# A change to a kernel

A Trainium2 kernel in raw Bass. Each change is traced through the code before it is run; then its result is given, and at the end why.

## The inputs

From the reference program:

~~~python
D_MODEL = 1024
BATCH = 1
SEQ = 256
DEPTH = 2
CHUNK = 64
Q_BLOCK = 128
N_MIXERS = 2
N_RET_LAYERS = (DEPTH + 1) // 2
N_DIFF_LAYERS = DEPTH // 2
MIX_WIDTH = D_MODEL
MEM_LEN = 256
MEM_HEADS = 4
MEM_HEAD_DIM = 64
MEM_WIDTH = MEM_HEADS * MEM_HEAD_DIM
MAIN_WIDTH = MIX_WIDTH - MEM_WIDTH
RET_HEADS = 6
RET_V_DIM = MAIN_WIDTH // RET_HEADS
RET_QK_DIM = RET_V_DIM // 2
DIFF_HEADS = 6
DIFF_HEAD_DIM = MAIN_WIDTH // (2 * DIFF_HEADS)
DIFF_V_DIM = 2 * DIFF_HEAD_DIM
IN_WIDTH = 3 * MAIN_WIDTH + MEM_WIDTH
FFN_DIM = -(-8 * D_MODEL // (3 * 256)) * 256
EPS = 1e-6
DEPTH_2 = 1
HEAD_DIM = 64
SSD_HEADS = 16
SSD_GROUPS = 2
SSD_STATE = 128
SSD_CONV = 4
SSD_CHUNK = 128
SSD_WIDTH = SSD_HEADS * HEAD_DIM
SSD_BC_WIDTH = SSD_GROUPS * SSD_STATE
SSD_XBC_WIDTH = SSD_WIDTH + 2 * SSD_BC_WIDTH
FOX_HEADS = 16
FOX_WIDTH = FOX_HEADS * HEAD_DIM
MIX_WIDTH_2 = SSD_WIDTH + FOX_WIDTH
D_FF = 2816
FFN_CONV = 3
NORM_EPS = 1e-6
Z_END = SSD_WIDTH
XBC_END = Z_END + SSD_XBC_WIDTH
def setup_inputs(seed=0):
    out = dict(first_inputs(seed))
    for name, value in second_inputs(seed + 1).items():
        if name != "x":
            out[name + "_2"] = value
    return out
def setup_inputs(seed=0):
    import zlib
    import numpy as np
    out = dict(_drawn_inputs(seed))
    spreads = {}
    factors = {'mem_norm_w': 8.0,
     'mem_q_norm_w': 8.0,
     'mem_k_norm_w': 8.0,
     'ret_gn_w': 3.983,
     'diff_q_norm_w': 5.045,
     'diff_k_norm_w': 5.384,
     'diff_lambda_q2': 8.0,
     'diff_subln_w': 5.259,
     'norm_mix_w_2': 4.131,
     'ssd_conv_b_2': 14.709,
     'ssd_norm_w_2': 24.561,
     'fox_q_norm_w_2': 22.566,
     'fox_k_norm_w_2': 8.0,
     'norm_ffn_w_2': 5.796,
     'ffn_conv_b_2': 6.099,
     'ssd_d_2': 64.0}
    for name, (base, spread) in spreads.items():
        noise = np.random.default_rng([zlib.crc32(name.encode()), seed]).standard_normal(out[name].shape)
        drawn = base * np.exp(spread * noise) if base else spread * noise
        out[name] = jnp.asarray(drawn.astype(out[name].dtype))
    for name, factor in factors.items():
        out[name] = (out[name] * factor).astype(out[name].dtype)
    return out
~~~

## The kernel

This version passes the check below. Parts that the changes do not touch are left out, as marked.

~~~python
import math
from contextlib import ExitStack
import numpy as np
import concourse.bass as bass
from concourse import mybir
P = 128
T = 256
DM = 1024
KT = DM // P
FF = 2816
FT = FF // P
RING = 4
AHEAD = 3
EPS = 1e-6
MASKED = 1e30
LAMBDA_INIT = 0.8 - 0.6 * math.exp(-0.3)
RET_HEADS = DIFF_HEADS = 6
SSD_HEADS = 16
PHASES = [("kv", 8, [8], 4),
          ("in0", 20, [8], 20), ("oa0", 8, [4], 8), ("ob0", 8, [4], 8), ("up0", 44, [8], 4), ("down0", 24, [8, 8, 6], 12),
          ("in1", 20, [8], 20), ("oa1", 8, [4], 8), ("ob1", 8, [4], 8), ("up1", 44, [8], 4), ("down1", 24, [8, 8, 6], 12),
          ("in2", 45, [8], 45), ("oa2", 8, [8], 8), ("ob2", 8, [8], 8), ("up2", 44, [8], 4), ("down2", 24, [8, 8, 6], 12)]
OUT_INPUTS = {"oa0": [6, 7, 0, 1], "ob0": [2, 3, 4, 5], "oa1": [6, 7, 0, 1], "ob1": [2, 3, 4, 5],
              "oa2": list(range(8)), "ob2": list(range(8, 16))}
# ... lines 25 to 32 left out
          ("skip", 8), ("ssdn", 8), ("foxq", 1), ("foxk", 1), ("conv3", 132), ("conv3b", 44), ("eps", 4)]
PCOL, _at = {}, 0
for _n, _w in PARAMS:
    PCOL[_n] = _at
# ... lines 37 to 43 stand in the diff
    _at += _w
NCONST = _at
def constants():
    c = np.zeros((P, NCONST), np.float32)
    def put(name, a):
        c[:, CCOL[name]:CCOL[name] + a.shape[1]] = a
    put("ident", np.eye(P))
    put("ones1024", np.full((P, P), 1 / 1024))
    put("ones512", np.full((P, P), 1 / 512))
    i, j = np.arange(T)[:, None], np.arange(T)[None, :]
    dist = np.where(j // 64 <= i // 64, np.abs(i - j), MASKED)
    causal = np.where(j <= i, 0, -MASKED)[:P, :P]
    put("dist", np.concatenate([dist[:P, :P], dist[P:]], 1))
    put("distT", np.concatenate([dist.T[:P], dist.T[P:, P:]], 1))
    put("causal", causal)
    put("means64", np.tile(np.kron(np.eye(2), np.full((64, 1), 1 / 64)), 16))
    put("means128", np.full((P, 32), 1 / 128))
    spread = np.zeros((32, P))
    for half in range(2):
        spread[half, 64 * half:64 * half + 64] = -1
        spread[2 + half, 64 * half:64 * half + 64] = 1
# ... lines 65 to 75 stand in the diff
            self.wide = [2]
        else:
            self.wide = [c for c, t in enumerate(ORDER.get(name, [])) if t in BY_TOKEN[name] and t % 2 == 0]
        self.name, self.n, self.blocks, self.ring0, self.out0 = name, n, blocks, ring0, out0
# ... lines 80 to 85 left out
        self.name_halves = name in HALVES
        self.inputs = OUT_INPUTS.get(name, list(range(sum(blocks))))
    def tile(self, i, c):
        g = self.ring0 + c
        return g % RING, g + self.body * i
    def out(self, i, c):
        return self.out0 + c // self.per - sum(w < c for w in self.wide) + self.body_outs * i
    def by_token(self, c):
# ... lines 94 to 99 stand in the diff
    def bank(self, i, c):
        return (self.out(i if type(i) is int else 0, c) - self.out0 + self.shift) % self.banks
    def freed(self, i, c):
        return self.freed_out(self.out(i, c)) if type(i) is int else self.out(i, c) - self.banks + 1
    def freed_out(self, n):
        b = self.bank_of[n]
        return max((m + 1 for m in range(n) if self.bank_of[m] == b), default=0)
def phases():
    at, out, all_, widths, bank_of = 0, 0, {}, [], []
    for name, n, blocks, body in PHASES:
        p = all_[name] = Phase(name, n, blocks, body, at, out)
        p.bank_of = bank_of
        p.shift = (bank_of[-1] + 1) % p.banks if bank_of else 0
        bank_of += [(j + p.shift) % p.banks for j in range(p.outs)]
        at, out = at + n, out + p.outs
        widths += [b * P for b in blocks] * (n // p.per)
    return all_, widths
def plans():
    plan = {0: [[] for _ in range(28)], 1: [[] for _ in range(28)], 2: [[] for _ in range(61)]}
    def at(layer, slot, kind, *key):
        plan[layer][slot].append((kind, *key))
    def norm(layer, slot, tile, soon=False):
# ... lines 122 to 125 left out
        plan[layer][slot + 2].insert(0, ("spread_soon" if soon else "spread", tile))
# ... lines 127 to 130 left out
    def unit(layer, slot, kind, h, maps=1):
# ... lines 132 to 157 left out
    for j, slot in enumerate((10, 12, 14)):
# ... lines 159 to 174 left out
    for t, slot in ((18, 2), (0, 3), (6, 5), (2, 7), (8, 9), (4, 13), (10, 15)):
        norm(1, slot, t)
    norm(1, 16, 6 + 64, True)
    for t, slot in ((8 + 64, 20), (10 + 64, 23)):
# ... lines 179 to 188 left out
    for h, slots in enumerate(((9, 10, 11, 12), (11, 12, 13, 14), (13, 14, 15, 18), (15, 16, 17, 19),
                               (18, 19, 20, 21), (20, 21, 22, 23))):
        first, soft, turned, last = slots
        at(1, last, "values", "diff", h)
# ... lines 193 to 197 left out
        else:
            for m in range(2):
                plan[1][soft].insert(0, ("softmax", "diff", h, 1 - m))
            at(1, turned, "weights", "diff", h)
    at(1, 18, "mix_high", 0)
    for h, slot in enumerate((9, 11, 13, 15, 18)):
# ... lines 204 to 210 left out
    for k, slot, low in ((2, 24, "mix_low"), (4, 26, "mix_low")):
        at(1, slot, "mix_high", k)
        at(1, slot, low, k)
    for t in range(8):
        at(2, 3 + t, "turn", 8 + t)
        at(2, 4 + t, "turn_copy", 8 + t)
# ... lines 217 to 223 stand in the diff
    for p in range(8):
        a = 18 + 2 * p
        at(2, max(a + 3, 22), "ssd_gate", p)
# ... lines 227 to 234 stand in the diff
        a = 21 + 6 * j
        norm(2, a + 2, 20 + 2 * j)
        norm(2, a + 4, 28 + 2 * j)
# ... lines 238 to 250 left out
    for g, slot in ((0, 29), (1, 40)):
# ... lines 252 to 256 left out
def program(nc, x_in, mem_in, params_in, consts_in, w, small_rows, out):
# ... lines 258 to 263 left out
    MUL, ADD, SUB = ALU.mult, ALU.add, ALU.subtract
    ds = bass.ds
    with ExitStack() as ctx:
        def sb(name, cols, dt=f32):
            return ctx.enter_context(nc.sbuf_tensor(name, [P, cols], dt))
        def sem(name):
            return ctx.enter_context(nc.semaphore(name))
        ring_raw = sb("ring_raw", RING * DM)
        ring_parts = sb("ring_parts", 2 * RING * DM, f32r)
        act_parts = sb("act_parts", 2 * FT * T, f32r)
# ... lines 274 to 285 left out
        small = scratch[0:80, :]
        gsum, gsq = sqsum, logs
        cb = u[:, 16 * T:19 * T]
# ... lines 289 to 294 left out
        tmp = sb("tmp", 3072)
# ... lines 296 to 298 left out
        bank = [ctx.enter_context(nc.psum_tensor(f"bank{b}", [P, 512], f32)) for b in range(2)]
# ... lines 300 to 312 left out
        tok_neg, tok_dt = tmp[:, 768:800], tmp[:, 800:832]
# ... lines 314 to 317 left out
        def ssd_w(h):
            return ssd_pair(h // 2)[:, (h % 2) * 384:(h % 2) * 384 + 384]
        def ssd_pair(p):
            room, a = ((tmp, 1920), (con, CCOL["dist"]), (u, 33 * T))[p % 3]
            return room[:, a:a + 768]
# ... lines 323 to 335 left out
        out_ready = sem("out_ready")
# ... lines 337 to 352 left out
        x_first, low_copied, gate_summed, silu_scaled = sem("x_first"), sem("low_copied"), sem("gate_summed"), sem("silu_scaled")
# ... lines 354 to 362 left out
        mix_hi, mix_lo = sem("mix_hi"), sem("mix_lo")
        pair_hi, pair_lo = sem("pair_hi"), sem("pair_lo")
        sloped = sem("sloped")
# ... lines 366 to 372 stand in the diff
        vals_hi = sem("values_hi")
        diff_out = sem("diff_out")
        fx_s, fx_m, fx_e, fx_r, fx_n, fx_t, fx_pt, fx_o, fx_out = (
            sem(f"fox_{s}") for s in ("s", "m", "e", "r", "n", "t", "pt", "o", "out"))
        exact = sem("exact")
        rows_stored = sem("rows_stored")
# ... lines 379 to 385 stand in the diff
        block = ctx.enter_context(nc.Block())
        def tile(buf, k, width=T):
            return buf[:, ds(k * T, width)]
# ... lines 389 to 401 left out
        def cmat(name, width=P):
            return con[:, CCOL[name]:CCOL[name] + width]
        def eps(which, rows=P):
# ... lines 405 to 407 left out
        def both(m):
            return m[:, :].unsqueeze(1).to_broadcast([P, 2, P])
        def tok(buf, c0, width, tt):
            return buf[:, tt * DM + c0:tt * DM + c0 + width]
        NORMS = [("mem", "kv", act_parts), ("attn0", "in0", xw_parts), ("ffn0", "up0", xw_parts),
                 ("attn1", "in1", xw_parts), ("ffn1", "up1", xw_parts), ("mix2", "in2", xw_parts),
# ... lines 414 to 416 left out
        SPEC = {(0, 20): ("means64", 1.0, 0, "memk0", 0), (0, 24): ("means64", 1.0, 0, "memk1", 0),
# ... lines 418 to 446 left out
        for layer in range(3):
# ... lines 448 to 480 left out
        def arrived(eng, layer, t):
# ... lines 482 to 486 left out
            elif layer == 0 and 20 <= t < 28:
                i, c = divmod((t | 1) - 20, 4)
                eng.wait_ge(out_ready, PH["kv"].out(i, c) + 1)
            elif layer == 2 and 8 <= t < 20:
                eng.wait_ge(conv_silu, t - 8 + 1)
            else:
                order = ORDER[f"in{layer}"]
                last = order.index(t)
                eng.wait_ge(out_ready, PH[f"in{layer}"].out(0, last) + 1)
# ... lines 496 to 536 left out
        def _(sp):
# ... lines 538 to 579 left out
            def store_rows():
                sp.wait_ge(dve_small, 7)
                for n, row in enumerate((0, 64)):
                    sp.dma_start(small_rows[16 * n:16 * n + 16, :], small[row:row + 16, 0:T]).then_inc(rows_stored, 16)
# ... lines 584 to 588 left out
                if p >= 3:
                    sp.wait_ge(ss_y, p - 2)
                load_rows(ssd_rows(p), 2 * p, ssd_loaded[p % 3])
            def load_fox(p):
# ... lines 593 to 599 stand in the diff
                if name in ("in2", "oa2"):
                    for c in range(n):
                        slot = c + (PH["in2"].n if name == "oa2" else 0)
                        if slot == 22:
                            store_rows()
                        load(ph, 0, c, n)
                        for p in SSD_LOADS.get(slot, ()):
# ... lines 607 to 621 left out
            last = PH["down2"]
            for m in range(KT):
                sp.wait_ge(out_ready, last.out0 + m + 1)
# ... lines 625 to 627 left out
        def _(pe):
            mm = nc.tensor.matmul
            def products(ps, a, parts, t, start, stop, halves=False, low_first=False):
                w_hi, w_lo = ring_hi[:, a:a + P], ring_lo[:, a:a + P]
                if halves and low_first:
                    mm(ps[:, 0:T], w_lo, high(parts, t), start=False, stop=False)
                    return mm(ps[:, 0:2 * T], w_hi, tile(parts, 2 * t, 2 * T), start=False, stop=stop)
                if halves:
                    mm(ps[:, 0:2 * T], w_hi, tile(parts, 2 * t, 2 * T), start=start, stop=False)
                else:
                    mm(ps[:, 0:T], w_hi, high(parts, t), start=start, stop=False)
                    mm(ps[:, 0:T], w_hi, low(parts, t), start=False, stop=False)
                return mm(ps[:, 0:T], w_lo, high(parts, t), start=False, stop=stop)
            def project(ph, i, c, parts, ready, halfway=None):
# ... lines 642 to 647 left out
                if part == 0 and c - 1 not in ph.wide:
                    freed = ph.freed(i, c)
                    if not (type(freed) is int and freed <= 0):
                        pe.wait_ge(out_ready, freed)
# ... lines 652 to 668 left out
                for k in range(ph.blocks[part]):
# ... lines 670 to 675 left out
                    a = slot * DM + k * P
                    end = part == ph.per - 1 and k == ph.blocks[part] - 1
                    last = products(bank[b], a, parts, t, kk == 0, end, ph.halves(i, c), k % 2 == 1)
                last.then_inc(tile_done, 1)
            def project_first_two(ph, parts, ready):
                for part in range(2):
                    for c in range(2):
                        pe.wait_ge(lo_done if part else first_lo, c + 1)
                        b = bank[ph.bank(0, c)]
                        for t in range(4 * part, 4 * part + 4):
                            if c == 0:
                                ready(t)
                            last = products(b, c * DM + t * P, parts, t, t == 0, t == KT - 1)
                        if part:
                            last.then_inc(tile_done, 1)
            def project_group(layer):
                ph = PH[f"ob{layer}"]
                ks = len(ph.inputs)
                for c in range(ph.n):
                    slot, g = ph.tile(0, c)
                    pe.wait_ge(lo_done, g + 1)
                    cuts = (0, ks // 2, ks) if c == 0 and ph.group > 1 else (0, ks)
                    for k0, k1 in zip(cuts, cuts[1:]):
                        for j in range(ph.group):
                            m = ph.group * c + j
                            n = ph.out0 + m
                            b = bank[ph.bank_of[n]]
                            if k0 == 0:
                                pe.wait_ge(out_ready, ph.freed_out(n))
                            for k in range(k0, k1):
# ... lines 706 to 712 stand in the diff
                if q == 0:
                    pe.wait_ge(ones_loaded, 16)
                pe.wait_ge(ss_done, KT * (q + 1))
                if q == 0:
                    mm(bank[7][:, 0:T], cmat("ones1024"), sqsum, start=True, stop=False)
                    pe.wait_ge(sq_done, KT)
                    for r in (KT - 2, KT - 1):
                        last = mm(bank[7][:, 0:T], cmat("ones1024"), two(sq, r % 2), start=False, stop=r == KT - 1)
                    last.then_inc(ms_done, 1)
                    return
                mm(bank[7][:, 0:T], cmat("ones1024"), sqsum, start=True, stop=True).then_inc(ms_done, 1)
            def root_by_token(q):
                pe.wait_ge(rstd_done, q + 1)
                for tt in range(2):
                    last = nc.tensor.transpose(bank[5][:, 16 * tt:16 * tt + 16], rstd[0:16, tt * P:(tt + 1) * P],
# ... lines 728 to 783 left out
            def spread(layer, t):
# ... lines 785 to 793 left out
            def heads_turn(layer, t, n):
# ... lines 795 to 800 left out
                if (layer, t) == (2, 20):
                    pe.wait_ge(act_small, 5)
# ... lines 803 to 809 left out
            def group_norm(layer, g):
                pe.wait_ge(gs_sum, 4 * g + 4)
                bank4_free()
                mm(bank[4][:, 0:T], cmat("ones512"), gsum, start=True, stop=True).then_inc(np_ms, 1)
# ... lines 814 to 918 left out
            def values(layer, kind, h):
# ... lines 920 to 950 left out
            def small_turn(layer, _):
                pe.wait_ge(cb_done, 2)
# ... lines 953 to 959 left out
            def ssd_out(layer, p):
                pe.wait_ge(ss_p, p + 1)
                pe.wait_ge(ss_x, p // 4 + 1)
                if p == 0:
                    pe.wait_ge(cb_done, 2)
# ... lines 965 to 1008 left out
        def _(act):
# ... lines 1010 to 1027 left out
            def stream_hi(q, m, src):
                name, _, parts = NORMS[q]
# ... lines 1030 to 1041 left out
            def inverse_root(q):
                act.wait_ge(ms_done, q + 1)
                A(logs, bank[7][:, 0:T], ACT.Ln, bias=eps(0)).then_inc(ln_done, 1)
                act.wait_ge(ln_done, q + 1)
                if q:
                    act.wait_ge(out_ready, PH[NORMS[q][1]].out0)
                A(rstd[:, :], logs, ACT.Exp, scale=-0.5).then_inc(root_done, 1)
# ... lines 1049 to 1071 left out
            def into_stream(q):
                def after(ph, i, c):
                    if c % ph.per == ph.per - 1:
                        n = ph.out(i, c)
                        act.wait_ge(out_ready, n + 1)
                        stream(q, n - ph.out0, x)
                return after
            def group_into_stream(layer, q):
                ph = PH[f"ob{layer}"]
                for c in range(ph.n):
                    split_hi(ph, 0, c)
                    for j in range(ph.group):
                        m = ph.group * c + j
                        act.wait_ge(out_ready, ph.out0 + m + 1)
                        stream(q, m, x)
            def ffn_split(p, h, f):
                act.wait_ge(prod_done, p + 1)
                A(high(act_parts, f), two(prod, h), ACT.Copy).then_inc(ffn_hi, 1)
# ... lines 1090 to 1093 left out
            def copy_low(layer, ph, i, c):
                act.wait_ge(tile_done, ph.tile(i, c)[1] + 1)
                if not (type(i) is int and c < 2):
                    act.wait_ge(out_ready, ph.out(i, c) - 1)
                A(two(low_half, c % 2), bank[ph.bank(i, c)][:, T:2 * T], ACT.Copy).then_inc(low_copied, 1)
            def swiglu(layer):
                def after(ph, i, c):
# ... lines 1101 to 1103 left out
                    if c % 2 == 0:
                        if not (type(i) is int and c == 0):
                            ffn_split(p - 1, 1 - h, 2 * i + h - 1)
                        act.wait_ge(out_ready, ph.out(i, c) + 1)
                        silu_gate(p, h, two(gate, h))
                return after
            def last_tap(n, taps, j, n_conv, b):
                act.wait_ge(out_ready, n + 1)
# ... lines 1112 to 1114 left out
                A(two(tap_a, b), halo[:, b * 264 + 4:b * 264 + 260], ACT.Identity,
                  scale=pcol(wname, j * taps + taps - 1), bias=pcol(bname, j)).then_inc(conv_a, 1)
# ... lines 1117 to 1150 left out
            def roots(n, y, scale, e, means):
                A(y, means, ACT.Ln, scale=scale, bias=eps(e)).then_inc(np_ln, 1)
                act.wait_ge(np_ln, n + 1)
                A(y, y, ACT.Exp, scale=-0.5).then_inc(np_rt, 1)
            def norm(layer, t):
                _, scale, e, _, _ = SPEC[layer, t]
# ... lines 1157 to 1173 left out
            def decays(layer, h):
                act.wait_ge(con_loaded, 16)
                A(u[:, DECAY + h * 384:DECAY + (h + 1) * 384], cmat("distT", 384), ACT.Exp, scale=LG[h]).then_inc(r_dec, 1)
# ... lines 1177 to 1208 left out
            def softmax(layer, kind, h, m):
# ... lines 1210 to 1214 left out
                for it, (a, width) in enumerate([(0, P), (P, T)]):
                    last = A(p[:, a:a + width], p[:, a:a + width], ACT.Copy, scale=rrow[:, c0 + it:c0 + it + 1])
                last.then_inc(sm_d, 1)
            def values(layer, kind, h):
# ... lines 1219 to 1225 left out
                A(high(act_parts, t - 12), bank[6][:, 0:T], ACT.Copy).then_inc(vals_hi, 1)
            def mix(layer, k):
                t = mixed_tile(act, layer, k)
                A(high(act_parts, k), tile(u, t), ACT.Copy).then_inc(mix_hi, 1)
            def mix_high(layer, k):
                t = mixed_tile(act, layer, k)
                A(pair_of(act_parts, k, 0), pair_tiles(u, t), ACT.Copy).then_inc(pair_hi, 1)
            def c_times_b(layer, _):
                act.wait_ge(cb_ps, 2)
                for g in range(2):
                    A(cb[:, g * 384:(g + 1) * 384], bank[4 + g][:, 0:384], ACT.Copy).then_inc(cb_done, 1)
            def small_steps(layer, s):
                z, neg = small[:, 0:T], small[:, T:2 * T]
                if s == 1:
                    act.wait_ge(dve_small, 2)
                    A(neg, neg, ACT.Exp).then_inc(act_small, 1)
                    act.wait_ge(act_small, 1)
                    A(neg, neg, ACT.Ln, bias=eps(3, 80)).then_inc(act_small, 1)
                    A(lam[0:16, 5:6], pcol("a_log", 0, 16), ACT.Exp).then_inc(act_small, 1)
            def small_tok(layer, _):
# ... lines 1246 to 1254 stand in the diff
                    for it, (a, width) in enumerate([(0, P), (P, T)]):
                        c = 2 * n + it
                        s = fox_p(n)[:, a:a + width]
                        last = A(s, s, ACT.Exp, bias=negmax[:, c:c + 1], scale=-1.0, accum_out=rowsum[:, c:c + 1])
                    last.then_inc(fx_e, 1)
            def fox_probs(layer, p):
                act.wait_ge(fx_r, p + 1)
                for n in range(2):
                    for it, (a, width) in enumerate([(0, P), (P, T)]):
                        w_ = fox_p(n)[:, a:a + width]
                        last = A(w_, w_, ACT.Copy, scale=rrow[:, 2 * n + it:2 * n + it + 1])
                last.then_inc(fx_n, 1)
            def fox_values(layer, p):
                act.wait_ge(fx_o, p + 1)
                A(high(act_parts, 8 + p), bank[6][:, 0:T], ACT.Copy).then_inc(fx_hi, 1)
# ... lines 1270 to 1275 left out
            def exact_copies():
                act.wait_ge(con_loaded, 16)
                for d in range(4):
                    A(spread_r[:, d * P:(d + 1) * P], cmat("spread"), ACT.Copy,
                      scale=con[:, CCOL["groups"] + d:CCOL["groups"] + d + 1]).then_inc(exact, 1)
            def silu_z(layer, _):
# ... lines 1282 to 1284 left out
            def lam_exp(layer, _):
                act.wait_ge(lam_ps, 1)
                A(lam[:, 2:4], bank[6][:, 0:2], ACT.Exp, scale=1024.0).then_inc(lam_e, 1)
# ... lines 1288 to 1316 left out
            for part, m0 in ((0, 2), (1, 4)):
                for g in range(2):
                    act.wait_ge(w_loaded[g] if part else half_loaded[g], 16)
                    a = g * DM + part * DM // 2
                    A(ring_hi[:, a:a + DM // 2], ring_raw[:, a:a + DM // 2], ACT.Copy).then_inc(hi_done if part else first_hi, 1)
# ... lines 1322 to 1352 left out
        def _(pool):
            G = nc.gpsimd
            def squares(q, m):
# ... lines 1356 to 1361 left out
                if m == 0:
                    if q:
                        pool.wait_ge(ms_done, q)
                    G.tensor_copy(sqsum, two(sq, r % 2)).then_inc(ss_done, 1)
                else:
                    pool.wait_ge(ss_done, r)
                    G.tensor_tensor(sqsum, sqsum, two(sq, r % 2), ADD).then_inc(ss_done, 1)
            def lo(p, h, f):
                pool.wait_ge(ffn_hi, p + 1)
                G.tensor_tensor(low(act_parts, f), two(prod, h), high(act_parts, f).bitcast(f32), SUB).then_inc(ffn_lo, 1)
            def ffn(layer):
                def pair(i, h):
# ... lines 1374 to 1377 left out
                    G.tensor_tensor(two(gate_s, h), two(gate_s, h), rstd[:, :], MUL).then_inc(silu_scaled, 1)
# ... lines 1379 to 1384 left out
            def conv_ffn():
                def product(i, h):
# ... lines 1387 to 1391 left out
                    G.tensor_tensor(two(prod, h), conv_out[:, T:2 * T], two(gate_s, h), MUL).then_inc(prod_done, 1)
# ... lines 1393 to 1398 left out
            def mix(layer, k):
                pool.wait_ge(mix_hi, number["mix", (layer, k)] + 1)
                G.tensor_tensor(low(act_parts, k), tile(u, mixed_tile(None, layer, k)),
                                high(act_parts, k).bitcast(f32), SUB).then_inc(mix_lo, 1)
            def ssd_square(layer, t):
                pool.wait_ge(gs_sq, t + 1)
                if t % 4 == 0:
                    pool.nop().then_inc(gs_sum, 1)
# ... lines 1407 to 1424 stand in the diff
                    b = fox_bias(p)[:, n, :]
                    sums = b[:, P:3 * P].rearrange("p (t c) -> p t c", t=2)
                    ends = b.rearrange("p (t c) -> p t c", t=3)[:, 0:3:2, :]
                    last = G.tensor_tensor(ends, sums, cmat("causal").unsqueeze(1).to_broadcast([P, 2, P]), SUB)
                last.then_inc(fx_b, 1)
            for q in (0, 1):
                for m in range(KT):
                    squares(q, m)
# ... lines 1433 to 1440 stand in the diff
                            mix(layer, *key)
                        if kind == "ssd_square":
                            ssd_square(layer, *key)
# ... lines 1444 to 1452 left out
        def _(dve):
            V = nc.vector
            def split_lo(ph, i, c):
# ... lines 1456 to 1462 left out
                width = WIDTH[g] if known else DM
                dve.wait_ge(hi_done, g + 1)
                a, b = slot * DM, slot * DM + width
                V.tensor_tensor(ring_lo[:, a:b], ring_raw[:, a:b], ring_hi[:, a:b].bitcast(f32), SUB).then_inc(lo_done, 1)
            def stream_lo(q, m, src):
                name, _, parts = NORMS[q]
# ... lines 1469 to 1471 left out
            def refine(q):
                dve.wait_ge(root_done, q + 1)
                v = bank[7][:, 0:T]
                V.scalar_tensor_tensor(v, v, eps(0), rstd[:, :], ADD, MUL).then_inc(newton, 1)
# ... lines 1476 to 1478 left out
                V.scalar_tensor_tensor(rstd[:, :], v, -3.0, rstd[:, :], ADD, MUL).then_inc(rstd_done, 1)
# ... lines 1480 to 1520 left out
            def evac_by_token(layer, t, ps):
                dst, c0 = WIDE[layer, t - 1]
                V.tensor_tensor(dst.rearrange("p (t c) -> p t c", t=2)[:, :, c0:c0 + T],
                                ps.rearrange("p (t c) -> p t c", t=2),
                                rstd_tok[:, :].unsqueeze(2).to_broadcast([P, 2, T]), MUL).then_inc(out_ready, 1)
            def kv_evac(ph, i, c, ps):
                t = 20 + 4 * i + c
                if ph.by_token(c):
                    evac_by_token(0, t, ps)
# ... lines 1530 to 1541 stand in the diff
                    if c % ph.per == ph.per - 1:
                        stream_lo(q, ph.out(i, c) - ph.out0, x)
                return after
            def group_into_stream(layer, q):
                ph = PH[f"ob{layer}"]
                for c in range(ph.n):
                    for j in range(ph.group):
                        m = ph.group * c + j
                        if j < ph.group - 1:
                            dve.wait_ge(ob_done, sum(PH[f"ob{l}"].outs - PH[f"ob{l}"].n for l in range(layer))
# ... lines 1552 to 1558 stand in the diff
                        stream_lo(q, KT - 1, x)
                    split_lo(ph, 0, c)
            def swiglu_evac(layer):
                def evac(ph, i, c, ps):
# ... lines 1563 to 1565 left out
                    if c % 2 == 0:
                        g = two(gate, h)
                        V.tensor_tensor(g, ps, two(low_half, 0), ADD).then_inc(gate_summed, 1)
                        dve.wait_ge(gate_summed, p + 1)
                        V.tensor_tensor(g, g, rstd[:, :], MUL).then_inc(out_ready, 1)
                    else:
                        V.tensor_tensor(two(val, h), ps, two(low_half, 1), ADD).then_inc(out_ready, 1)
                return evac
            def swiglu_after(layer):
                def after(ph, i, c):
                    if c % 2 == 1:
                        h = c // 2
                        p = FT * layer + 2 * i + h
                        dve.wait_ge(out_ready, ph.out(i, c) + 1)
# ... lines 1580 to 1584 left out
            def halo_evac(ph, i, c, ps):
                b = c % 2
                V.tensor_tensor(halo[:, b * 264 + 4:b * 264 + 260], ps, rstd[:, :], MUL).then_inc(out_ready, 1)
            def other_taps(wname, taps, j, n_conv, b, into):
# ... lines 1589 to 1592 left out
                for s, (done, dst) in enumerate(chain):
                    V.scalar_tensor_tensor(dst, halo[:, b * 264 + 3 - s:b * 264 + 259 - s],
                                           pcol(wname, j * taps + taps - 2 - s), acc, MUL, ADD).then_inc(done, 1)
# ... lines 1596 to 1611 left out
            def in_evac(layer):
                def evac(ph, i, c, ps):
# ... lines 1614 to 1616 left out
                    elif t == SMALL:
                        dve.wait_ge(ss_done, 6 * KT)
                        dve.wait_ge(rstd_done, 6)
                        V.memset(small[:, 3 * T:4 * T], 0.0).then_inc(small_zero, 1)
                        V.tensor_tensor(small[:, 0:T], ps[0:80, :], rstd[0:80, :], MUL).then_inc(out_ready, 1)
                    elif layer == 2 and c < 12:
                        halo_evac(ph, i, c, ps)
                    else:
                        V.tensor_tensor(tile(u, t), ps, rstd[:, :], MUL).then_inc(out_ready, 1)
# ... lines 1626 to 1632 left out
            def newton_step(n, y, v=None):
                dve.wait_ge(np_rt, n + 1)
                v = norm_bank(n)[:, 0:y.shape[1]] if v is None else v
                V.scalar_tensor_tensor(v, v, eps(0), y, ADD, MUL).then_inc(np_nt, 1)
# ... lines 1637 to 1640 left out
            def head_sums(layer, t):
# ... lines 1642 to 1645 left out
                V.tensor_reduce(head_means(n), normed(n).rearrange("p (h d) -> p h d", d=64), AX, ADD).then_inc(head_ms, 1)
            def norm(layer, t):
                n = norm_no(layer, t)
                if heads_by_token(layer, t):
                    y = head_roots(n)
                    v = newton_step(n, y, head_means(n))
                    V.scalar_tensor_tensor(y, v, -3.0 / SPEC[layer, t][1], y, ADD, MUL).then_inc(np_nt, 1)
                    dve.wait_ge(np_nt, 5 * n + 3)
                    q = u[:, t * T:(t + 2) * T].rearrange("p (h d) -> p h d", d=64)
                    V.tensor_tensor(q, q, y.unsqueeze(2).to_broadcast([P, 8, 64]), MUL).then_inc(np_nt, 2)
# ... lines 1656 to 1658 left out
                V.scalar_tensor_tensor(y, v, -3.0 / SPEC[layer, t][1], y, ADD, MUL).then_inc(np_nt, 1)
# ... lines 1660 to 1664 left out
                V.scalar_tensor_tensor(root_parts[:, :], y, con[:, CCOL["groups"] + 4:CCOL["groups"] + 5],
                                       root_hi[:, :].bitcast(f32), MUL, SUB).then_inc(np_nt, 1)
            def norm_out(layer, t):
                _, scale, _, name, k = SPEC[layer, t]
# ... lines 1669 to 1680 left out
            def group_out(layer, g):
# ... lines 1682 to 1684 left out
                V.scalar_tensor_tensor(y, v, -3.0, y, ADD, MUL).then_inc(np_nt, 3)
# ... lines 1686 to 1733 left out
            def softmax(layer, kind, h, m):
# ... lines 1735 to 1750 left out
                elif m == 1:
# ... lines 1752 to 1754 left out
                    for it, (a, width) in enumerate([(0, P), (P, T)]):
                        last = V.scalar_tensor_tensor(p[:, a:a + width], p[:, a:a + width],
                                                      rrow[:, c + it:c + it + 1], first[:, a:a + width], MUL, ADD)
                    last.then_inc(diffed, 1)
            def values(layer, kind, h):
                t, full = filled(layer, kind, h)
                if kind == "mem" and full:
                    dve.wait_ge(vals_hi, 2 * layer + t - 17)
                    V.tensor_tensor(low(act_parts, t - 12), bank[6][:, 0:T], high(act_parts, t - 12).bitcast(f32),
                                    SUB).then_inc(sm_out, 1)
            def small_steps(layer, s):
                z, neg, dt, lg = (small[:, k * T:(k + 1) * T] for k in range(4))
                if s == 0:
                    dve.wait_ge(out_ready, PH["in2"].out0 + 13)
                    V.tensor_scalar(z, z, pcol("small_b", 0, 80), None, ADD).then_inc(dve_small, 1)
                    dve.wait_ge(dve_small, 1)
                    V.scalar_tensor_tensor(neg, z, -1.0, z, MUL, ALU.min).then_inc(dve_small, 1)
                if s == 2:
                    dve.wait_ge(act_small, 3)
                    dve.wait_ge(small_zero, 1)
                    V.scalar_tensor_tensor(dt[0:16], z[0:16], 0.0, neg[0:16], ALU.max, ADD).then_inc(dve_small, 1)
                    V.scalar_tensor_tensor(lg[64:80], z[64:80], 0.0, neg[64:80], ALU.min, SUB).then_inc(dve_small, 1)
                    dve.wait_ge(dve_small, 4)
                    V.tensor_scalar(lg[0:16], dt[0:16], lam[0:16, 5:6], -1.0, MUL, MUL).then_inc(dve_small, 1)
# ... lines 1779 to 1793 stand in the diff
            def ssd_steps(layer, g):
                if g == 0:
                    dve.wait_ge(act_small, 5)
# ... lines 1797 to 1799 left out
                V.tensor_tensor(xg, xg, dt.unsqueeze(3).to_broadcast([P, 2, 8, 64]), MUL).then_inc(ss_x, 1)
            def ssd_skip(layer, t):
                dve.wait_ge(ss_y, t + 1)
                y = tile(u, 8 + t)
                V.scalar_tensor_tensor(y, y, pcol("skip", t), bank[5][:, 0:T], MUL, ADD).then_inc(ss_s, 1)
            def fox_scores(layer, p):
# ... lines 1806 to 1808 left out
                for n in range(2):
                    dve.wait_ge(fx_s, 2 * p + n + 1)
                    s = fox_p(n)
                    for it, (a, width) in enumerate([(0, P), (P, T)]):
                        last = V.tensor_tensor_reduce(s[:, a:a + width], bank[2 + n][:, a:a + width],
                                                      fox_bias(p)[:, n, a:a + width], 1.0, 3e38, ADD, ALU.min,
# ... lines 1815 to 1821 left out
            def fox_values(layer, p):
                dve.wait_ge(fx_hi, p + 1)
                V.tensor_tensor(low(act_parts, 8 + p), bank[6][:, 0:T], high(act_parts, 8 + p).bitcast(f32),
# ... lines 1825 to 1827 left out
                dve.wait_ge(z_silu, 1)
                y = tile(u, 8 + t)
                V.tensor_tensor(y, y, tile(u, t), MUL).then_inc(ss_g, 1)
# ... lines 1831 to 1837 stand in the diff
                def steps(ph, i, c):
                    planned = PLAN[layer][slot0 + c]
                    if layer and kinds is EARLY:
                        probs_wait = any(step[0] == "fox_probs" for step in planned)
                        last = ("ssd_skip", "fox_probs") if probs_wait else ("ssd_skip", "norm_out")
                        planned = sorted(planned, key=lambda step: step[0] in last)
                    for kind, *key in planned:
                        if kind in kinds:
                            DO[kind](layer, *key)
                return steps
            EARLY = {"norm_out", "softmax", "ssd_weights", "ssd_skip", "fox_probs", "gated_early", "mix_low_early"}
# ... lines 1849 to 1859 left out
            for hi, done, part, m0 in ((first_hi, first_lo, 0, 2), (hi_done, lo_done, 1, 4)):
                for g in range(2):
                    dve.wait_ge(hi, g + 1)
                    a = g * DM + part * DM // 2
                    V.tensor_tensor(ring_lo[:, a:a + DM // 2], ring_raw[:, a:a + DM // 2],
                                    ring_hi[:, a:a + DM // 2].bitcast(f32), SUB).then_inc(done, 1)
# ... lines 1866 to 1917 left out
def kernel(**inputs):
# ... lines 1919 to 1935 left out
    small = np.zeros((DM, P), np.float32)
# ... lines 1937 to 1950 left out
    def put(name, v):
        par[0:v.shape[0], PCOL[name]:PCOL[name] + v.shape[1]] = v
# ... lines 1953 to 1969 left out
    bias = np.zeros((80, 1), np.float32)
# ... lines 1971 to 1979 left out
    put("eps", np.tile(np.array([[EPS, 64 * EPS, EPS / (1 - LAMBDA_INIT) ** 2, 1.0]], np.float32), (P, 1)))
# ... lines 1981 to 1994 left out
~~~

## The check

Each version is built for the chip and then run in the instruction-level simulator with its race detector on. The run must end, and the outputs must be finite and agree with the reference within bounds. A version can fail by a data race, a semaphore race, a deadlock, NaN or inf, wrong values, a read of memory that it has not written, or a refusal by the build. The simulator fills memory that was never written with NaN and refuses most reads of bytes that still belong to an earlier tile. The race detector takes semaphore waits and drains, with what follows from them, as order. Queue order serves between TensorE's matmuls and transposes, except in the row-tile case below; on another engine it does not order a compute instruction's write after an earlier compute instruction's read, whatever the distance. It also counts as data races, when nothing orders them, two engines on one PSUM bank and 32-partition quadrant, reads included; two matmuls from different row tiles of one tiling mode into one bank and quadrant; and two Pool instructions in which different Q7 cores both read or both write the same 16 partitions, the cores being counted from each operand's start partition. A wait on an engine's compute instruction covers its earlier compute instructions. Most reads of SBUF or PSUM bytes last written under another tensor's name are refused, padding included.

## Change 1, to the kernel above

~~~diff
--- before.py
+++ after.py
@@ -37,7 +37,7 @@
     _at += _w
 NPARAM = _at
 CONSTS = [("ident", 128), ("ones1024", 128), ("ones512", 128),
-          ("dist", 384), ("distT", 384), ("causal", 128), ("keep", 128), ("means64", 32), ("means128", 32), ("spread", 128), ("groups", 5)]
+          ("dist", 384), ("distT", 384), ("causal", 128), ("earlier", 128), ("means64", 32), ("means128", 32), ("spread", 128), ("groups", 5)]
 CCOL, _at = {}, 0
 for _n, _w in CONSTS:
     CCOL[_n] = _at
@@ -65,11 +65,11 @@
     put("spread", np.tile(spread, (4, 1)))
     low = np.isin(np.arange(P) % 32, (2, 3))[:, None]
     put("groups", np.concatenate([np.kron(np.eye(4), np.ones((32, 1))), low], 1))
-    put("keep", (j >= i)[:P, :P])
+    put("earlier", causal.T)
     return c
 BY_TOKEN = {"in0": range(6, 12), "in1": [*range(0, 12), *range(12, 18)], "in2": range(20, 44)}
 QK_BY_TOKEN = {1: range(0, 12), 2: range(20, 36)}
-HALVES = ("up0", "up1", "down0", "down1", "down2")
+HALVES = ("up0", "up1", "down0", "down1", "down2", "oa2", "ob2")
 class Phase:
     def __init__(self, name, n, blocks, body, ring0, out0):
         if name == "kv":
@@ -94,6 +94,8 @@
         return c in self.wide or c - 1 in self.wide
     def halves(self, i, c):
         first_turn = type(i) is int and i == 0
+        if self.name == "ob2" and c >= self.n - 2:
+            return False
         return self.name_halves and not (self.per == 3 and not first_turn and c >= self.body - self.per)
     def finishes(self, c):
         return c % self.per == self.per - 1 and c not in self.wide
@@ -217,7 +219,6 @@
     at(2, 13, "cb", 0)
     for s, slot in enumerate((13, 14, 14)):
         at(2, slot, "small", s)
-    at(2, 15, "cb_keep", 0)
     at(2, 15, "small_turn", 0)
     at(2, 16, "small_tok", 0)
     at(2, 21, "z_silu", 0)
@@ -227,8 +228,9 @@
         at(2, max(a + 4, 23), "ssd_square", p)
         at(2, a + 2, "ssd_out", p)
         at(2, a + 2, "ssd_weights", p)
-        at(2, a, "ssd_clamp", p)
-        at(2, a + 1, "ssd_decay", p)
+        at(2, a - 1, "ssd_mask", p)
+        for n in range(2):
+            at(2, a + n, "ssd_decay", 2 * p + n)
     at(2, 16, "ssd_steps", 0)
     at(2, 18, "ssd_steps", 1)
     for j in range(4):
@@ -366,7 +368,7 @@
         lam_in, lam_ps, lam_e, lam_done = sem("lam_in"), sem("lam_ps"), sem("lam_e"), sem("lam_done")
         small_zero = sem("small_zero")
         dve_small, act_small, pe_small = sem("dve_small"), sem("act_small"), sem("pe_small")
-        cb_ps, cb_done, cb_kept = sem("cb_ps"), sem("cb_done"), sem("cb_kept")
+        cb_ps, cb_done = sem("cb_ps"), sem("cb_done")
         ss_bc, ss_e, ss_p, ss_y, ss_s, ss_g, ss_x = (sem(f"ssd_{s}") for s in ("bc", "e", "p", "y", "s", "g", "x"))
         diffed, sm_d = sem("diffed"), sem("soft_d")
         fx_hi = sem("fox_hi")
@@ -379,7 +381,6 @@
         ssd_loaded = [sem(f"ssd_loaded{n}") for n in range(3)]
         fox_loaded = [sem(f"fox_loaded{n}") for n in range(2)]
         fx_b = sem("fox_bias")
-        ss_c = sem("ssd_clamped")
         gs_sq, gs_sum = sem("group_sq"), sem("group_sum")
         z_silu = sem("z_silu")
         stored = sem("stored")
@@ -593,7 +594,7 @@
                 if p >= 2:
                     sp.wait_ge(fx_m, 2 * (p - 2) + 2)
                 load_rows(fox_bias(p)[:, :, P:P + T], 16 + 2 * p, fox_loaded[p % 2])
-            SSD_LOADS = {23: (0, 1), 25: (2,), **{23 + 2 * p: (p,) for p in range(3, 8)}}
+            SSD_LOADS = {22: (0, 1), 24: (2,), **{22 + 2 * p: (p,) for p in range(3, 8)}}
             FOX_LOADS = {31 + 3 * p: p for p in range(8)}
             for name, n, _, _ in PHASES:
                 ph = PH[name]
@@ -706,7 +707,8 @@
                                 t = ph.inputs[k]
                                 if m == 0:
                                     pe.wait_ge(*mixed(layer, t))
-                                last = products(b, slot * DM + (j * ks + k) * P, act_parts, t, k == 0, k == ks - 1)
+                                last = products(b, slot * DM + (j * ks + k) * P, act_parts, t, k == 0, k == ks - 1,
+                                                ph.halves(0, c), k % 2 == 1)
                             if k1 == ks:
                                 last.then_inc(ob_done if j < ph.group - 1 else tile_done, 1)
             def mean_square(q):
@@ -1246,9 +1248,12 @@
                 act.wait_ge(pe_small, 1)
                 A(tok_neg, bank[4][:, 0:32], ACT.Copy, scale=-1.0).then_inc(act_small, 1)
                 A(tok_dt, bank[4][:, 32:64], ACT.Copy).then_inc(act_small, 1)
-            def ssd_decay(layer, p):
-                act.wait_ge(ss_bc, 2 * p + 2)
-                A(ssd_pair(p), ssd_pair(p), ACT.Exp).then_inc(ss_e, 1)
+            def ssd_decay(layer, h):
+                act.wait_ge(ss_bc, h // 2 + 1)
+                for tt, (a, width) in enumerate(((0, T), (T, P))):
+                    w_ = ssd_w(h)[:, a:a + width]
+                    last = A(w_, w_, ACT.Exp, bias=tok_neg[:, 16 * tt + h:16 * tt + h + 1])
+                last.then_inc(ss_e, 1)
             def fox_scores(layer, p):
                 for n in range(2):
                     act.wait_ge(fx_m, 2 * p + n + 1)
@@ -1407,18 +1412,13 @@
                 else:
                     pool.wait_ge(gs_sum, t)
                     G.tensor_tensor(gsum, gsum, gsq, ADD).then_inc(gs_sum, 1)
-            def ssd_clamp(layer, p):
+            def ssd_mask(layer, p):
                 pool.wait_ge(ssd_loaded[p % 3], 16 * (p // 3 + 1))
-                if p == 0:
-                    pool.wait_ge(act_small, 4)
-                heads_of = (2 * p, 2 * p + 1)
-                for h in heads_of:
-                    d = ssd_w(h)
-                    G.tensor_scalar(d[:, T:T + P], d[:, P:T], tok_neg[:, 16 + h:17 + h], 0.0, ADD, ALU.min).then_inc(ss_c, 1)
-                pool.wait_ge(ss_c, 2 * p + 2)
-                for h in heads_of:
-                    d = ssd_w(h)
-                    G.tensor_scalar(d[:, 0:T], d[:, 0:T], tok_neg[:, h:h + 1], 0.0, ADD, ALU.min).then_inc(ss_bc, 1)
+                for h in (2 * p, 2 * p + 1):
+                    sums = ssd_w(h)[:, 0:T].rearrange("p (t c) -> p t c", t=2)
+                    ends = ssd_w(h).rearrange("p (t c) -> p t c", t=3)[:, 0:3:2, :]
+                    last = G.tensor_tensor(ends, sums, cmat("earlier").unsqueeze(1).to_broadcast([P, 2, P]), ADD)
+                last.then_inc(ss_bc, 1)
             def forget_bias(layer, p):
                 pool.wait_ge(fox_loaded[p % 2], 16 * (p // 2 + 1))
                 for n in range(2):
@@ -1433,8 +1433,8 @@
             for layer in range(3):
                 for steps in PLAN[layer]:
                     for kind, *key in steps:
-                        if kind == "ssd_clamp":
-                            ssd_clamp(layer, *key)
+                        if kind == "ssd_mask":
+                            ssd_mask(layer, *key)
                         if kind == "fox_bias":
                             forget_bias(layer, *key)
                         if kind == "mix":
@@ -1530,12 +1530,14 @@
                     return
                 V.tensor_tensor(tile(u, t), ps, rstd[:, :], MUL).then_inc(out_ready, 1)
             x_firsts = [0]
+            def add_second(m, b):
+                V.tensor_tensor(tile(x, m), tile(x, m), b[:, T:2 * T], ADD).then_inc(x_first, 1)
+                x_firsts[0] += 1
+                dve.wait_ge(x_first, x_firsts[0])
             def add_to_x(ph, i, c, ps):
                 m = ph.out(i, c) - ph.out0
                 if ph.halves(i, c):
-                    V.tensor_tensor(tile(x, m), tile(x, m), bank[ph.bank(i, c)][:, T:2 * T], ADD).then_inc(x_first, 1)
-                    x_firsts[0] += 1
-                    dve.wait_ge(x_first, x_firsts[0])
+                    add_second(m, bank[ph.bank(i, c)])
                 V.tensor_tensor(tile(x, m), tile(x, m), ps, ADD).then_inc(out_ready, 1)
             def into_stream(q):
                 def after(ph, i, c):
@@ -1552,7 +1554,10 @@
                                         + (ph.group - 1) * c + j + 1)
                         else:
                             dve.wait_ge(tile_done, ph.tile(0, c)[1] + 1)
-                        V.tensor_tensor(tile(x, m), tile(x, m), bank[ph.bank_of[ph.out0 + m]][:, 0:T], ADD).then_inc(out_ready, 1)
+                        b = bank[ph.bank_of[ph.out0 + m]]
+                        if ph.halves(0, c):
+                            add_second(m, b)
+                        V.tensor_tensor(tile(x, m), tile(x, m), b[:, 0:T], ADD).then_inc(out_ready, 1)
                         if m:
                             stream_lo(q, m - 1, x)
                     if c == ph.n - 1:
@@ -1779,15 +1784,10 @@
                     V.memset(neg, 1.0).then_inc(dve_small, 1)
                     dve.wait_ge(dve_small, 6)
                     V.tensor_tensor_scan(z, neg, lg, 0.0, MUL, ADD).then_inc(dve_small, 1)
-            def cb_keep(layer, _):
-                dve.wait_ge(cb_done, 2)
-                kept = cb.rearrange("p (g t c) -> p g t c", g=2, t=3)[:, :, 0:3:2, :]
-                V.tensor_tensor(kept, kept, cmat("keep").unsqueeze(1).unsqueeze(1).to_broadcast([P, 2, 2, P]),
-                                MUL).then_inc(cb_kept, 1)
             def ssd_weights(layer, p):
                 if p == 0:
-                    dve.wait_ge(cb_kept, 1)
-                dve.wait_ge(ss_e, p + 1)
+                    dve.wait_ge(cb_done, 2)
+                dve.wait_ge(ss_e, 2 * p + 2)
                 s = ssd_pair(p).rearrange("p (n c) -> p n c", n=2)
                 g = p // 4
                 V.tensor_tensor(s, s, cb[:, g * 384:(g + 1) * 384].unsqueeze(1).to_broadcast([P, 2, 384]), MUL).then_inc(ss_p, 1)
@@ -1831,7 +1831,7 @@
             DO = {"head_sums": head_sums, "norm": norm, "norm_out": norm_out, "norm_soon": norm_out, "group_out": group_out, "ret_scores": ret_scores, "gated": gated, "gated_early": gated, "scores": scores,
                   "maxima_mid": scores, "softmax_mid": softmax, "norm_mid": norm_out, "mix_low": mix_low,
                   "mix_low_early": mix_low,
-                  "softmax": softmax, "values": values, "small": small_steps, "cb_keep": cb_keep, "ssd_weights": ssd_weights, "ssd_steps": ssd_steps,
+                  "softmax": softmax, "values": values, "small": small_steps, "ssd_weights": ssd_weights, "ssd_steps": ssd_steps,
                   "ssd_skip": ssd_skip, "ssd_gate": ssd_gate, "fox_scores": fox_scores, "fox_probs": fox_probs,
                   "fox_values": fox_values}
             def follow(layer, slot0, kinds):
~~~

### Trace

1. Hunks in order.
 - The constant `keep` (0/1) becomes `earlier` (`causal.T`), with the same 128 columns.
 - `HALVES` gains oa2 and ob2; `halves` returns False for ob2 with c ≥ 6.
 - The plan drops `cb_keep`. `ssd_clamp` at a becomes `ssd_mask` at a-1, and `ssd_decay` becomes per head at a and a+1.
 - Semaphores `cb_kept` and `ss_c` go.
 - `SSD_LOADS` move one slot earlier.
 - `project_group` passes halves and low_first.
 - ACT `ssd_decay` adds a bias from `tok_neg`.
 - Pool `ssd_mask` adds the mask in place of the clamps.
 - DVE gains `add_second`, used in `add_to_x` and `group_into_stream`.
 - DVE loses `cb_keep`; `ssd_weights` waits `cb_done` 2 and `ss_e` 2p+2.

2. Is the mask turned the right way? `causal` is 0 where j<=i and -1e30 elsewhere, so its transpose is 0 where j>=i. Here the partition i is the source token and the column j the target. The old `(j >= i)` kept the same set. The name `causal` is still bound when `put` runs. The orientation is right.

3. Mask geometry for head h: `ssd_w(h)` has 384 columns. `sums` is columns 0:128 and 128:256; `ends` is 0:128 and 256:384. Block 0 is written exactly in place. Block 1 reads 128:256 and writes 256:384, so nothing overlaps wrongly. Columns 128:256 stay unmasked, which suits source half 0 with target half 1. ACT then takes 0:256 with bias column h and 256:384 with column 16+h, as the old `tok_neg[:, h:h+1]` and `tok_neg[:, 16 + h:17 + h]` did. All 384 columns have a writer: the load for 0:256, the mask for the rest.

4. Does dropping the `min` overflow the exponential? A kept element is a later cumulative sum minus an earlier one. The steps are dt times -exp(a_log), hence not positive, so the kept exponent is at most zero. A masked one is near -1e30 and gives 0. Multiplying by finite `cb` gives 0 where `keep` gave 0. Values agree.

5. Counts. `ss_bc` rises once per pair, on the second Pool instruction. ACT for h=0 and 1 waits 1, for h=6 and 7 waits 4, for h=15 waits 8. `ss_e` rises once per head: DVE waits 2 for p=0, 8 for p=3, 16 for p=7. DVE's `cb` read is now covered by `cb_done` 2, which ACT raises after both copies. These counts match.

6. Load moves. SP at slot 22 runs `store_rows()` and then pairs 0 and 1; pair 2 goes at 24, pair 3 at 28, pair 7 at 36. Pairs from 3 wait `ss_y` p-2, raised by `ssd_out(p-3)` at plan slot 14+2p. Pool's mask is at 17+2p, so load and consumer moved by the same single slot. No cycle shows. What `load_rows` waits on is left out.

7. Halves. For k even, `w_hi` times [high|low] fills 0:512 and `w_lo` times high adds to 0:256. At k=0 start is on the 512-wide matmul, so the whole bank is freshly written. For k odd the order reverses with start False and the stop on the last. The right total is the sum of both halves. `add_second` adds T:2T to x, waits its own `x_first` count, then `ps` is added and `out_ready` rises. That closes the read-after-write on x and frees the bank only after both reads. For ob2 c=0..5 both PE and DVE ask `ph.halves(0, c)`; for 6 and 7 both get False. oa0 and ob0 are not in the list, so their path is unchanged. The 512 fp32 columns fit one bank.

8. Are the low parts ready for the wider matmul? The old sequence read `low(parts, t)` as its second matmul under the same waits, and the new first matmul follows the same `pe.wait_ge(*mixed(layer, t))`. Nothing is read that lacked a wait.

9. Next the removed wait. The old Pool code had `if p == 0: pool.wait_ge(act_small, 4)`, ordering its `tok_neg` read after ACT's `A(tok_neg, bank[4][:, 0:32], ...)`. Now ACT reads `tok_neg` as a pointer bias. Program order on ACT puts `small_tok` (slot 16) before `ssd_decay` 0 (slot 18). Is that order by a semaphore? The Trainium skill, on the Vector engine, reports stale per-partition scalars after a same-engine write without a wait, a ScalarE accumulator used as the next op's scale included. This kernel itself waits on ACT's own results: `act.wait_ge(act_small, 1)` between the Exp and the Ln on `neg`.

10. Could the order follow indirectly? `ssd_decay` waits only `ss_bc` 1. That rests on Pool's mask, which waits only `ssd_loaded`. The load follows SP's `store_rows`, which waits `dve_small` 7, from the slot-14 scan. That scan comes before `small_tok`, whose transposes (slot 15) feed `pe_small`. No link holds `act_small` 4.

11. Other links: DVE's `ssd_steps` 0 waits `act_small` 5 at slot 16, and PE's `heads_turn` (2, 20) waits it at about slot 25. ACT could inherit the first through a later DVE evacuation. With AHEAD 3 and RING 4, ACT splitting tile 21 at slot 18 would need tile 17 finished. If in2 uses two banks, that needs the evacuation of tile 15, before DVE's slot 16. The ACT splitting lines and the bank count are left out, so an order through them is possible but not shown. Slot 22's weight load would similarly rest on tile 18's split, at about slot 15.

12. Remaining Pool places: the two mask instructions of a pair touch different columns of the same partitions, core for core. Operands are SBUF fp32, legal for Pool. ACT's two slices of a head are disjoint, so no wait between them is needed.

13. Weighing: the arithmetic, counts, halves and slots close. The one open access is the `tok_neg` bias in `ssd_decay` for heads 0 and 1, whose producer is on the same ACT queue and whose wait was removed with the Pool code. Printed lines give no semaphore order from `act_small` 4 to it, and queue order alone is not order on ScalarE. The forecast is a data race on `tok_neg`, with a pass possible if an unseen ACT wait supplies the link.

Verdict before the run: it fails with a data race (chance of passing: 45 in 100).

### Result

The version failed with a data race.

~~~text
RaceCondition: Single-core race (core 0)
READ(tmp) without proper synchronization with prior op WRITE(tmp) which is Activation instruction #716, but this READ is only synchronized with Activation instructions through #714.
Prior Instruction I-8394 : ACT Activation wait:S[pe_small]>=1 out=[dt.float32@tmp_set+768:[[3072, 128], [1, 32]]] in=[dt.float32@bank4_set:[[512, 128], [1, 32]], 0, -1, 0] func=ActivationFunctionType.Copy  update:S[act_small]++1
Current Instruction I-8403 : ACT Activation wait:S[ssd_bc]>=1 out=[dt.float32@tmp_set+1920:[[3072, 128], [1, 256]]] in=[dt.float32@tmp_set+1920:[[3072, 128], [1, 256]], dt.float32@tmp_set+768:[[3072, 128], [1, 1]], 1, 0] func=ActivationFunctionType.Exp 
~~~

## Trying a fix

Step 9 found this fault. I-8394 is the `tok_neg` copy in `small_tok`, ACT #716, raising `act_small` to 4; I-8403 is `ssd_decay` for head 0, synchronized only through #714. A repair can supply an ACT wait on `act_small` before head 0.

~~~diff
--- before.py
+++ after.py
@@ -1250,4 +1250,6 @@
                 A(tok_dt, bank[4][:, 32:64], ACT.Copy).then_inc(act_small, 1)
             def ssd_decay(layer, h):
+                if h == 0:
+                    act.wait_ge(act_small, 5)
                 act.wait_ge(ss_bc, h // 2 + 1)
                 for tt, (a, width) in enumerate(((0, T), (T, P))):
~~~

The count 5 is the three increments of `small_steps` plus the two of `small_tok`, so it covers the `tok_neg` write and leaves no increment uncounted. ACT issues all five before head 0, so no cycle arises, and later heads inherit the order. The remaining risk is a second fault behind the first, such as a left-out reuse of `tmp` columns 768:800 while ACT still reads them, or the earlier loads. That is judged less likely than a pass. Chance of passing: 85 in 100.

The patched version passed the check.

The pass confirms that the ACT wait closes the race on `tok_neg` and that no second fault lay behind it in the check; the patched version was not run on a chip. The patch cures the fault. Count 4 would cover the `tok_neg` write, so count 5 also holds head 0 for the `tok_dt` copy. No part of the change is given up.

## Why change 1 failed

The rule comes from the check's statement of order: queue order serves between TensorE's matmuls and transposes, except in the row-tile case, and ScalarE needs a semaphore wait or a drain, or what follows from them, between a write and a later read of it. In the kernel before the change, Pool read `tok_neg` behind `pool.wait_ge(act_small, 4)`, and the decay on ACT read no `tok_neg`.

Harm on a chip is unclear (not run). The Trainium skill's Vector engine page measured stale values where a ScalarE accumulator output is the very next op's `scale`. Here at least the `tok_dt` copy lies between.

The trace in hindsight. The forecast of a data race on `tok_neg` was right. Steps 9 and 10 decided it, and they hold: the Pool wait left with the clamps, and no link to `act_small` 4 was found, though `load_rows` is left out.

Step 11 rested on left-out splitting lines and an unseen bank count. Its doubt, that ACT might inherit `act_small` 5 through an evacuation, is settled by the message: no such order reached the read. The patched version keeps the mask, halves and load moves that steps 2 to 8 went through.

To carry over. When a change moves a read onto the engine that writes the operand and deletes the old reader's wait, check that a semaphore wait or a drain, directly or through other waits, still orders the new read after the write, because queue order on ScalarE does not serve.
